# A change to a kernel

A Trainium2 kernel in Tile for eight cores. Each change is traced through the code before it is run; then its result is given, and at the end why.

## The inputs

From the reference program:

~~~python
D_MODEL = 2048
BATCH = 1
SEQ = 256
DEPTH = 2
N_MIXERS = 2
PLE_DIM = 256
CONV_K = 31
FFN_CONV_K = 3
D_FF = 5632
DIFF_HEAD_DIM = 128
DIFF_HEADS = D_MODEL // (2 * DIFF_HEAD_DIM)
Q_BLOCK = 128
N_CONV_LAYERS = (DEPTH + 1) // 2
N_ATTN_LAYERS = DEPTH // 2
RMS_EPS = 1e-6
LN_EPS = 1e-5
MASK_VALUE = -1e30
kernel_name = "hybrid_conformer_conv_diff_attn_convffn"
_drawn_inputs = setup_float32
def setup_float32(seed: int = 0) -> dict:
    key = jax.random.key(0)
    ks = jax.random.split(key, 32)
    D, F, dh = D_MODEL, D_FF, DIFF_HEAD_DIM
    na, nb = N_CONV_LAYERS, N_ATTN_LAYERS
    nrm = lambda k, shape, s: jax.random.normal(k, shape, jnp.float32) * s
    gain = lambda k, shape: 1.0 + 0.05 * jax.random.normal(k, shape, jnp.float32)
    return {
        "x": nrm(ks[0], (BATCH, SEQ, D), 1.0),
        "p": nrm(ks[1], (DEPTH, BATCH, SEQ, PLE_DIM), 1.0),
        "pre_mix_g": gain(ks[2], (DEPTH, D)),
        "post_mix_g": gain(ks[3], (DEPTH, D)),
        "conv_w_pw1": nrm(ks[4], (na, D, 2 * D), D ** -0.5),
        "conv_b_pw1": nrm(ks[5], (na, 2 * D), 0.02),
        "conv_w_dw": nrm(ks[6], (na, CONV_K, D), CONV_K ** -0.5),
        "conv_b_dw": nrm(ks[7], (na, D), 0.02),
        "conv_ln_g": gain(ks[8], (na, D)),
        "conv_ln_b": nrm(ks[9], (na, D), 0.02),
        "conv_w_pw2": nrm(ks[10], (na, D, D), D ** -0.5),
        "conv_b_pw2": nrm(ks[11], (na, D), 0.02),
        "attn_w_qkv": nrm(ks[12], (nb, D, 3 * D), D ** -0.5),
        "attn_lambda_q1": nrm(ks[13], (nb, dh), 0.1),
        "attn_lambda_k1": nrm(ks[14], (nb, dh), 0.1),
        "attn_lambda_q2": nrm(ks[15], (nb, dh), 0.1),
        "attn_lambda_k2": nrm(ks[16], (nb, dh), 0.1),
        "attn_subln_g": gain(ks[17], (nb, 2 * dh)),
        "attn_w_o": nrm(ks[18], (nb, D, D), D ** -0.5),
        "pre_ffn_g": gain(ks[19], (DEPTH, D)),
        "post_ffn_g": gain(ks[20], (DEPTH, D)),
        "ffn_w_in": nrm(ks[21], (DEPTH, D, 2 * F), D ** -0.5),
        "ffn_w_dw": nrm(ks[22], (DEPTH, FFN_CONV_K, 2 * F), FFN_CONV_K ** -0.5),
        "ffn_w_out": nrm(ks[23], (DEPTH, F, D), F ** -0.5),
        "ple_pre_g": gain(ks[24], (DEPTH, D)),
        "ple_w_gate": nrm(ks[25], (DEPTH, D, D), D ** -0.5),
        "ple_b_gate": nrm(ks[26], (DEPTH, D), 0.02),
        "ple_w_proj": nrm(ks[27], (DEPTH, PLE_DIM, D), PLE_DIM ** -0.5),
        "ple_post_g": gain(ks[28], (DEPTH, D)),
    }
def setup_float32(seed=0):
    import zlib
    import numpy as np
    out = dict(_drawn_inputs(seed))
    spreads = {}
    factors = {'attn_lambda_q1': 64.0,
     'attn_lambda_k1': 54.752,
     'attn_subln_g': 2.691,
     'ple_pre_g': 4.48,
     'ple_b_gate': 24.143,
     'attn_lambda_q2': 6.281,
     'attn_lambda_k2': 6.853}
    for name, (base, spread) in spreads.items():
        noise = np.random.default_rng([zlib.crc32(name.encode()), seed]).standard_normal(out[name].shape)
        drawn = base * np.exp(spread * noise) if base else spread * noise
        out[name] = __import__('jax').numpy.asarray(drawn.astype(out[name].dtype))
    for name, factor in factors.items():
        out[name] = (out[name] * factor).astype(out[name].dtype)
    return out
def setup_inputs():
    return {k: jnp.asarray(v).astype(jnp.bfloat16) for k, v in setup_float32(0).items()}
~~~

## The kernel

This version passes the check below. Parts that the changes do not touch are left out, as marked.

~~~python
import math
from concourse import mybir
import concourse.bass as bass
G = [list(range(8))]
X8 = ("core_a", "core_b", "hbm")
AF = mybir.ActivationFunctionType
OP = mybir.AluOpType
AX = mybir.AxisListType
BF = mybir.dt.bfloat16
FP = mybir.dt.float32
EPS = 1e-6
LN_EPS = 1e-5
KC = 16
LAMBDA_INIT = 0.8 - 0.6 * math.exp(-0.3 * 1)
def input_shard_spec():
    return {
        "conv_w_dw": (None, None, X8),
        "conv_b_dw": (None, X8),
        "conv_ln_g": (None, X8),
        "conv_ln_b": (None, X8),
        "conv_w_pw2": (None, X8, None),
        "attn_w_o": (None, X8, None),
        "ffn_w_out": (None, X8, None),
        "ple_w_gate": (None, None, X8),
        "ple_b_gate": (None, X8),
        "ple_w_proj": (None, None, X8),
    }
def kernel(tc, ins, outs):
    nc = tc.nc
    pid_s = nc.sync.partition_id()
    pid_a = nc.scalar.partition_id()
    out_d = outs[0]
    from contextlib import ExitStack
    with ExitStack() as es:
        const = es.enter_context(tc.sbuf_pool(name="const", bufs=1))
        w4 = es.enter_context(tc.sbuf_pool(name="w4", bufs=17))
        w5 = es.enter_context(tc.sbuf_pool(name="w5", bufs=11))
        gat = es.enter_context(tc.sbuf_pool(name="gat", bufs=2))
        wk = es.enter_context(tc.sbuf_pool(name="wk", bufs=2))
        sm = es.enter_context(tc.sbuf_pool(name="sm", bufs=2))
        ps_acc = es.enter_context(tc.psum_pool(name="psacc", bufs=4))
        ps_mm = es.enter_context(tc.psum_pool(name="psmm", bufs=2))
        ps_ch = es.enter_context(tc.psum_pool(name="psch", bufs=2))
        nc.scalar.preload_act_table_set("natural_log_exp_and_others")
        ident = const.tile([128, 128], BF, name="ident")
        nc.gpsimd.memset(ident[:], 0.0)
        nc.gpsimd.affine_select(out=ident[:], in_=ident[:], compare_op=OP.not_equal, fill=1.0, base=0,
                                pattern=[[-1, 128]], channel_multiplier=1)
        onesD = const.tile([128, 128], BF, name="onesD")
        nc.vector.memset(onesD[:], 1.0 / 2048)
        epsc = const.tile([128, 2], FP, name="epsc")
        nc.vector.memset(epsc[:, 0:1], EPS)
        nc.vector.memset(epsc[:, 1:2], LN_EPS)
        xrow = w4.tile([32, 2048], BF, tag="w4", name="xrow")
        set1 = w4.tile([128, 2048], BF, tag="w4", name="set1")
        set2 = w4.tile([128, 2048], BF, tag="w4", name="set2")
        xv = ins["x"][0].rearrange("(a b) d -> a b d", a=2)
        for hf in range(2):
            nc.sync.dma_start(out=xrow[hf * 16:(hf + 1) * 16, :], in_=xv[hf, bass.ds(pid_s * 16, 16), :])
        garow = [const.tile([96, 128], BF, name=f"garow{i}") for i in range(2)]
        gnames = ["pre_mix_g", "post_mix_g", "pre_ffn_g", "post_ffn_g", "ple_pre_g", "ple_post_g"]
        for i, n in enumerate(gnames):
            nc.scalar.dma_start(out=garow[i // 3][(i % 3) * 32:(i % 3) * 32 + 32, :],
                                in_=ins[n].rearrange("l (c p) -> (l c) p", p=128))
        lrow = const.tile([16, 128], BF, name="lrow")
        bp = ins["conv_b_pw1"]
        r2 = lambda ap: ap.rearrange("l (j p) -> (l j) p", p=128)
        nc.scalar.dma_start(out=lrow[0:2, :], in_=r2(bp[:, bass.ds(pid_a * 256, 256)]))
        nc.scalar.dma_start(out=lrow[2:4, :], in_=r2(bp[:, bass.ds(pid_a * 256 + 2048, 256)]))
        nc.gpsimd.dma_start(out=lrow[4:6, :], in_=r2(ins["conv_b_dw"]))
        nc.gpsimd.dma_start(out=lrow[6:8, :], in_=r2(ins["conv_ln_g"]))
        nc.gpsimd.dma_start(out=lrow[8:10, :], in_=r2(ins["conv_ln_b"]))
        nc.gpsimd.dma_start(out=lrow[10:14, :], in_=r2(ins["ple_b_gate"]))
        nc.gpsimd.dma_start(out=lrow[14:16, :], in_=r2(ins["attn_subln_g"]))
        b2row = const.tile([16, 128], BF, name="b2row")
        nc.gpsimd.dma_start(out=b2row[:], in_=ins["conv_b_pw2"].rearrange("l (c p) -> (l c) p", p=128))
        dwrow = set2[0:31, 1408:1664]
        nc.scalar.dma_start(out=dwrow, in_=ins["conv_w_dw"][0])
        fdrow = set2[0:6, 0:1408]
        fdv = ins["ffn_w_dw"].rearrange("l k f -> (l k) f")
        nc.scalar.dma_start(out=fdrow[:, 0:704], in_=fdv[:, bass.ds(pid_a * 704, 704)])
        nc.scalar.dma_start(out=fdrow[:, 704:768], in_=fdv[:, bass.ds(pid_a * 704 + 5632 + 640, 64)])
        nc.scalar.dma_start(out=fdrow[:, 768:1408], in_=fdv[:, bass.ds(pid_a * 704 + 5632, 640)])
        prow = set1[:, 0:1024].rearrange("p (a b) -> p a b", a=4)
        nc.scalar.dma_start(out=prow, in_=ins["p"].rearrange("l b (h t) d -> t (l b h) d", t=128))
        lamrow = set1[:, 1024:1536].rearrange("p (a b) -> p a b", a=4)
        for i, n in enumerate(["attn_lambda_q1", "attn_lambda_k1", "attn_lambda_q2", "attn_lambda_k2"]):
            nc.gpsimd.dma_start(out=lamrow[:, i, :], in_=ins[n][0].partition_broadcast(128))
        hist = []
        def wload(out, in_, pace=True):
            i = nc.sync.dma_start(out=out, in_=in_)
            if not pace:
                return
            if len(hist) >= 2:
                tc.add_manual_dep(i.ins, hist[-2].ins.name,
                                  mybir.DependencyInfo(mybir.DependencyClass.Sync, mybir.DependencyReason.DATA),
                                  reason="pace weight loads")
            hist.append(i)
        def cols(name, l, off, width, stepper=256):
            kper = 2048 // width
            ts = []
            src = ins[name][l].rearrange("(k p) f -> p k f", p=128)
            for u in range(KC // kper):
                t = w4.tile([128, kper, width], BF, tag="w4", name=f"{name}{l}_{off}_{u}")
                sl = src[:, u * kper:(u + 1) * kper, :]
                if stepper:
                    sl = sl[:, :, bass.ds(pid_s * stepper + off, width)]
                wload(t[:], sl)
                ts.append(t)
            return lambda k, a, b: ts[k // kper][:, k % kper, a:b]
        def rows(name, l, starts):
            ts = []
            for s in starts:
                t = w4.tile([128, 2048], BF, tag="w4", name=f"{name}{l}_{s}")
                wload(t[:], ins[name][l, s:s + 128, :])
                ts.append(t)
            return ts
        def load_win(l):
            ts = []
            src = ins["ffn_w_in"][l].rearrange("(k p) f -> p k f", p=128)
            for u in range(8):
                t = w5.tile([128, 2, 1408], BF, tag="w5", name=f"win{l}_{u}")
                for d, so, n in ((0, 0, 704), (704, 5632 + 640, 64), (768, 5632, 640)):
                    wload(t[:, :, d:d + n], src[:, 2 * u:2 * u + 2, bass.ds(pid_s * 704 + so, n)], pace=(n > 64))
                ts.append(t)
            return ts
        WOUT = [0, 128, 256, 384, 512, 576]
        pw1_src = ins["conv_w_pw1"][0].rearrange("(k p) f -> p k f", p=128)
        pw1 = []
        for u in range(4):
            t = w4.tile([128, 4, 512], BF, tag="w4", name=f"pw1_{u}")
            for h in range(2):
                wload(t[:, :, h * 256:(h + 1) * 256],
                      pw1_src[:, 4 * u:4 * u + 4, bass.ds(pid_s * 256 + h * 2048, 256)])
            pw1.append(t)
        wproj = const.tile([128, 2, 2, 256], BF, name="wproj")
        for l in range(2):
            wload(wproj[:, l, :, :], ins["ple_w_proj"][l].rearrange("(k p) f -> p k f", p=128))
        pw2 = rows("conv_w_pw2", 0, [0, 128])
        mask = const.tile([128, 256], FP, name="mask")
        nc.gpsimd.memset(mask[:], 0.0)
        nc.gpsimd.affine_select(out=mask[:, 128:256], in_=mask[:, 128:256], compare_op=OP.is_ge, fill=-1e30, base=0,
                                pattern=[[-1, 128]], channel_multiplier=1)
        ones256 = const.tile([128, 128], BF, name="ones256")
        nc.vector.memset(ones256[:], 1.0 / 256)
        onesF = const.tile([128, 16], FP, name="onesF")
        nc.vector.memset(onesF[:], 1.0)
        onesLN = const.tile([128, 128], FP, name="onesLN")
        nc.vector.memset(onesLN[:], 1.0 / (2048 * 16))
        msum = const.tile([128, 16], BF, name="msum")
        with nc.allow_low_precision(reason="0/1 selector"):
            nc.vector.tensor_reduce(out=msum[:], in_=ident[:].rearrange("p (r t) -> p t r", t=16), axis=AX.X, op=OP.add)
        pe = [0.0]
        def mm(out, lhsT, rhs, start=True, stop=True):
            n = 1
            for d in rhs.shape[1:]:
                n *= d
            pe[0] += max(27.0, n * 0.52) * (4 if rhs.dtype == FP else 1)
            nc.tensor.matmul(out, lhsT, rhs, start=start, stop=stop)
# ... lines 160 to 178 left out
        gv = const.tile([128, 6, 2, KC], FP, name="gv")
        pt = ps_ch.tile([128, 512], FP, tag="ch", name="pt")
        mm(pt[:, :32], garow[0][0:32, :], ident[0:32, 0:32])
        nc.vector.tensor_copy(gv[:, 0, :, :].rearrange("p b c -> p (b c)"), pt[:, :32])
        G_PREMIX, G_POSTMIX, G_PREFFN, G_POSTFFN, G_PLEPRE, G_PLEPOST = range(6)
        def recip1p(e):
            nc.vector.tensor_scalar_min(e, e, 1e18)
            nc.scalar.activation(e, e, AF.Ln, bias=1.0)
            nc.scalar.activation(e, e, AF.Exp, scale=-1.0)
        def sig_mul(out, e, x):
            recip1p(e)
            nc.vector.tensor_mul(out, x, e)
        hst = [const.tile([128, KC, 16], FP, name=f"hst{i}") for i in range(2)]
        def bc_t(ap):
            return ap[:, None, :].to_broadcast([128, KC, 16])
        def bc_c(ap):
            return ap[:, :, None].to_broadcast([128, KC, 16])
        def rstd_of(src, lag):
            sq = sm.tile([128, KC, 16], BF, tag="sq", name="sq")
            nc.scalar.activation(sq[:], src, AF.Square)
            st = ps_ch.tile([128, 512], FP, tag="ch", name="st")
            yield (lag, 0)
            for c in range(KC):
                mm(st[:, 0:16], onesD[:], sq[:, c, :], start=(c == 0), stop=(c == KC - 1))
            r = sm.tile([128, 16], FP, tag="rstd", name="r")
            nc.scalar.activation(r[:], st[:, 0:16], AF.Ln, bias=epsc[:, 0:1])
            nc.scalar.activation(r[:], r[:], AF.Exp, scale=-0.5)
            return r
        def prenorm_gather(hf, gi, l, lag=1700):
            h = hst[hf]
            hg = sm.tile([128, KC, 16], FP, tag="hg", name="hg")
            nc.vector.tensor_mul(hg[:], h[:], bc_c(gv[:, gi, l, :]))
            r = yield from rstd_of(h[:], lag)
            hn = sm.tile([128, KC, 16], BF, tag="hn", name="hn")
            nc.vector.tensor_mul(hn[:], hg[:], bc_t(r[:]))
            hT[hf] = gather(hn, hf)
        def gather(hn, hf):
            g = gat.tile([128, 8, KC, 16], BF, tag=f"g{hf}", name=f"g{hf}", bufs=1)
            with tc.collective(replica_groups=G, shared_outs=[g[:]], sems=1) as cc:
                inc = cc.remote_dma_broadcast_einops(g[:], hn[:], remote_sem=cc.sems[0], repeat="R p c t -> S p R c t")
                cc.wait_inc(cc.sems[0], inc, acquire=[g[:]])
            return g
        def postnorm(hf, y, gi, l, lag=500):
            h = hst[hf]
            yg = sm.tile([128, KC, 16], FP, tag="yg", name="yg")
            r = yield from rstd_of(y, lag)
            nc.vector.tensor_mul(yg[:], y, bc_c(gv[:, gi, l, :]))
            nc.vector.tensor_mul(yg[:], yg[:], bc_t(r[:]))
            nc.vector.tensor_add(h[:], h[:], yg[:])
        def reduce_tokens(hf, psb, bias=None):
            src = wk.tile([128, 2048], BF, tag="a2a_s", name="a2a_s")
# ... lines 230 to 234 left out
            rx = wk.tile([128, 2048], BF, tag="a2a_r", name="a2a_r")
# ... lines 236 to 240 left out
            yp = ps_ch.tile([128, 512], FP, tag="ch", name="yp")
# ... lines 242 to 246 left out
            yb = sm.tile([128, KC, 16], FP, tag="yb", name="yb")
            nc.vector.tensor_add(yb[:], y, bc_c(bias))
            return yb[:]
        hT = [None, None]
        A2A_LAG = 3400
        GATHER_LAG = 3500
        def stage0(hf):
            yp = ps_ch.tile([128, 512], FP, tag="ch", name="x0")
            for c in range(KC):
                mm(yp[:, c * 16:(c + 1) * 16], xrow[:, c * 128:(c + 1) * 128], ident[0:32, hf * 16:(hf + 1) * 16])
            nc.vector.tensor_copy(hst[hf][:].rearrange("p c t -> p (c t)"), yp[:, 0:256])
            yield from prenorm_gather(hf, G_PREMIX, 0, 900)
        dwc = const.tile([128, 2, 31], FP, name="dwc")
        diag = [w5.tile([128, 22, 128], BF, tag="w5", name=f"diag{i}") for i in range(3)]
        def diag_of(j, tap):
            i = j * 31 + tap
            return diag[i // 22][:, i % 22, :]
        lv = const.tile([128, 32], FP, name="lv")
        BA, BG, BDW, LNG, LNB, BGATE, SUBG, B2 = 0, 2, 4, 6, 8, 10, 14, 16
        lvh = const.tile([128, 16], FP, name="lvh")
        fdc = const.tile([128, 11, 6], FP, name="fdc")
        pT = const.tile([128, 2, 2, 256], BF, name="pT")
        projh = const.tile([128, 2, 2, 256], BF, name="projh")
        lam2 = const.tile([128, 2], FP, name="lam2")
        lame = const.tile([128, 2], FP, name="lame")
        lams = const.tile([128, 4], FP, name="lams")
        lt = const.tile([128, 3], FP, name="lt")
        win = wout = wgate = wq = wkk = wv = wo = None
        def load_rest():
            nonlocal win, wout, wgate, wq, wkk, wv, wo
            win = [load_win(0), None]
            wout = [rows("ffn_w_out", 0, WOUT), None]
            wgate = [cols("ple_w_gate", 0, 0, 256, 0), None]
            wq = cols("attn_w_qkv", 0, 0, 256)
            wkk = cols("attn_w_qkv", 0, 2048, 256)
            wv = cols("attn_w_qkv", 0, 4096, 256)
            wo = rows("attn_w_o", 0, [0, 128])
            win[1] = load_win(1)
            wout[1] = rows("ffn_w_out", 1, WOUT)
            wgate[1] = cols("ple_w_gate", 1, 0, 256, 0)
        def prep_small():
            pt = ps_ch.tile([128, 512], FP, tag="ch", name="pt")
            for j in range(2):
                mm(pt[:, j * 31:(j + 1) * 31], dwrow[:, j * 128:(j + 1) * 128], ident[0:31, 0:31])
            nc.vector.tensor_copy(dwc[:].rearrange("p a b -> p (a b)"), pt[:, 0:62])
            nc.gpsimd.affine_select(out=diag[0][:], in_=dwc[:, 0, 0:22, None].to_broadcast([128, 22, 128]), compare_op=OP.is_equal, fill=0.0,
                                    base=0, pattern=[[0, 22], [-1, 128]], channel_multiplier=1)
            nc.gpsimd.affine_select(out=diag[1][:], in_=dwc[:, :, :].rearrange("p a b -> p (a b)")[:, 22:44, None].to_broadcast([128, 22, 128]), compare_op=OP.is_equal, fill=0.0,
                                    base=0, pattern=[[0, 22], [-1, 128]], channel_multiplier=1)
            nc.gpsimd.affine_select(out=diag[2][:, 0:18, :], in_=dwc[:, 1, 13:31, None].to_broadcast([128, 18, 128]), compare_op=OP.is_equal, fill=0.0,
                                    base=0, pattern=[[0, 18], [-1, 128]], channel_multiplier=1)
            pt = ps_ch.tile([128, 512], FP, tag="ch", name="pt")
            mm(pt[:, :96], garow[0][:], ident[0:96, 0:96])
            mm(pt[:, 96:192], garow[1][:], ident[0:96, 0:96])
            nc.vector.tensor_copy(gv[:, 1:6, :, :].rearrange("p a b c -> p (a b c)"), pt[:, 32:192])
            pt = ps_ch.tile([128, 512], FP, tag="ch", name="pt")
            mm(pt[:, 0:16], lrow[:], ident[0:16, 0:16])
            mm(pt[:, 16:32], b2row[:], ident[0:16, 0:16])
            nc.vector.tensor_copy(lv[:], pt[:, 0:32])
            nc.vector.tensor_scalar_mul(lvh[:], lv[:, 0:16], -1.0)
            nc.vector.tensor_scalar_mul(lv[:, SUBG:SUBG + 2], lv[:, SUBG:SUBG + 2], 1.0 - LAMBDA_INIT)
        def prep_late():
            yield (15000, 1)
            pt = ps_ch.tile([128, 512], FP, tag="ch", name="pt")
# ... lines 311 to 315 left out
            for l in range(2):
                yield (0, 1)
                pt = ps_ch.tile([128, 512], FP, tag="ch", name="pt")
# ... lines 319 to 323 left out
                pt = ps_ch.tile([128, 512], FP, tag="ch", name="pt")
# ... lines 325 to 329 left out
            ltmp = wk.tile([128, 2, 128], FP, tag="t1k", bufs=4, name="ltmp")
# ... lines 331 to 341 left out
        u_g = const.tile([128, 2, 30 + 256], BF, name="u_g")
        nc.vector.memset(u_g[:, :, 0:30], 0.0)
        z = const.tile([128, 11, 2 + 256], BF, name="z")
        nc.vector.memset(z[:, :, 0:2], 0.0)
        def hk(g, k):
            return g[:, :, k, :]
        def pw1_glu(hf):
            ps = ps_mm.tile([128, 4, 128], FP, tag="mm", name="pw1ps")
            for c4 in (2, 3, 0, 1):
                yield (GATHER_LAG if c4 == 2 else 0, 2)
                for k in range(KC):
                    mm(ps[:, c4, :], pw1[k // 4][:, k % 4, c4 * 128:(c4 + 1) * 128], hk(hT[hf], k), start=(k == 0), stop=(k == KC - 1))
            for j in range(2):
                th = wk.tile([128, 128], FP, tag="t5", bufs=8, name="th")
                a2 = wk.tile([128, 128], FP, tag="t5", bufs=8, name="a2")
                nc.scalar.activation(th[:], ps[:, 2 + j, :], AF.Exp, bias=lvh[:, BG + j:BG + j + 1], scale=-1.0)
                nc.scalar.activation(a2[:], ps[:, j, :], AF.Identity, bias=lv[:, BA + j:BA + j + 1])
                sig_mul(u_g[:, j, 30 + hf * 128:30 + (hf + 1) * 128], th[:], a2[:])
        uc = [None, None]
        CONV_LAG = 2200
        lnx = [None, None]
        def conv31(hf):
            ps = ps_mm.tile([128, 4, 128], FP, tag="mm", name="cvps")
            u = wk.tile([128, 2, 2, 128], FP, tag="t2k", bufs=3, name="uc")
            for j in range(2):
                yield (CONV_LAG if j == 0 else 0, 1)
                for tap in range(31):
                    mm(ps[:, j, :], diag_of(j, tap), u_g[:, j, hf * 128 + tap:hf * 128 + tap + 128], start=(tap == 0), stop=(tap == 30))
                nc.scalar.activation(u[:, 0, j, :], ps[:, j, :], AF.Identity, bias=lv[:, BDW + j:BDW + j + 1])
            nc.vector.tensor_mul(u[:, 1, :, :], u[:, 0, :, :], u[:, 0, :, :])
            uc[hf] = u
            yield (1200, 0)
            st = ps_ch.tile([128, 512], FP, tag="ch", name="lnst")
            for j in range(2):
                mm(st[0:16, 0:256], onesF[:], u[:, :, j, :], start=(j == 0), stop=(j == 1))
            ss = wk.tile([16, 256], FP, tag="t1k", bufs=4, name="ss")
            nc.vector.tensor_copy(ss[:], st[0:16, 0:256])
            sr = wk.tile([128, 256], FP, tag="t1k", bufs=4, name="sr")
            with tc.collective(replica_groups=G, shared_outs=[sr[:]], sems=1) as cc:
                inc = cc.remote_dma_broadcast_einops(sr[:], ss[:], remote_sem=cc.sems[0], repeat="R p f -> S (R p) f")
                cc.wait_inc(cc.sems[0], inc, acquire=[sr[:]])
            lnx[hf] = sr
        def ln_pw2(hf):
            u = uc[hf]
            yield (2500, 0)
            st = ps_ch.tile([128, 512], FP, tag="ch", name="lnt")
            mm(st[:, 0:256], onesLN[:], lnx[hf][:])
            mu = st[:, 0:128]
            m = wk.tile([128, 3, 128], FP, tag="lnm", name="lnm")
            nc.vector.tensor_copy(m[:, 0, :], mu)
            nc.vector.tensor_mul(m[:, 1, :], m[:, 0, :], m[:, 0, :])
            nc.vector.tensor_sub(m[:, 2, :], st[:, 128:256], m[:, 1, :])
            nc.vector.tensor_scalar_max(m[:, 2, :], m[:, 2, :], 0.0)
            nc.scalar.activation(m[:, 2, :], m[:, 2, :], AF.Ln, bias=epsc[:, 1:2])
            nc.scalar.activation(m[:, 2, :], m[:, 2, :], AF.Exp, scale=-0.5)
            v = wk.tile([128, 2, 128], FP, tag="t1k", bufs=4, name="lnv")
            nc.vector.tensor_sub(v[:], u[:, 0, :, :], m[:, 0:1, :].to_broadcast([128, 2, 128]))
            nc.vector.tensor_mul(v[:], v[:], m[:, 2:3, :].to_broadcast([128, 2, 128]))
            s = wk.tile([128, 2, 128], BF, tag="t5", bufs=8, name="lns")
            for j in range(2):
                nc.scalar.activation(v[:, j, :], v[:, j, :], AF.Identity, bias=lv[:, LNB + j:LNB + j + 1], scale=lv[:, LNG + j:LNG + j + 1])
            e = wk.tile([128, 2, 128], FP, tag="t1k", bufs=4, name="lne")
            nc.scalar.activation(e[:], v[:], AF.Exp, scale=-1.0)
            sig_mul(s[:], e[:], v[:])
            return (yield from row_parallel([s[:, j, :] for j in range(2)], pw2, 5800, 1))
        def row_parallel(lhs, w, lag, prio, early=0):
            psb = [ps_acc.tile([128, 512], FP, tag="acc", name=f"acc{n}") for n in range(4)]
            for n in range(4):
                if early:
                    yield (300 if n == 0 else 0, prio)
                    for k in range(early):
                        mm(psb[n][:], lhs[k], w[k][:, n * 512:(n + 1) * 512], start=(k == 0), stop=False)
            for n in range(4):
                yield ((lag, prio) if n == 0 else (0, 0))
                for k in range(early, len(lhs)):
                    mm(psb[n][:], lhs[k], w[k][:, n * 512:(n + 1) * 512], start=(k == 0), stop=(k == len(lhs) - 1))
            return psb
        act = [const.tile([128, 6, 128], BF, name=f"act{i}") for i in range(2)]
        for hf in range(2):
            nc.vector.memset(act[hf][0:64, 5, :], 0.0)
        GROUPS = [[0, 5, 1, 6], [2, 7, 3, 8], [4, 9, 10]]
        def ffn(l, hf):
            g = hT[hf]
            for gi, grp in enumerate(GROUPS):
                ps = ps_mm.tile([128, 4, 128], FP, tag="mm", name="wips")
                for i, ct in enumerate(grp):
                    yield (GATHER_LAG if gi + i == 0 else 0, 3)
                    for k in range(KC):
                        w = win[l][k // 2]
                        if ct < 5:
                            lhs = w[:, k % 2, ct * 128:(ct + 1) * 128]
                        elif ct < 10:
                            lhs = w[:, k % 2, 768 + (ct - 5) * 128:768 + (ct - 4) * 128]
                        else:
                            lhs = w[:, k % 2, 640:768]
                        mm(ps[:, i, :], lhs, hk(g, k), start=(k == 0), stop=(k == KC - 1))
                n = len(grp)
                zo = gi * 4
                nc.scalar.activation(z[:, zo:zo + n, 2 + hf * 128:2 + (hf + 1) * 128], ps[:, 0:n, :], AF.Copy)
                acc = wk.tile([128, 4, 128], FP, tag="t2k", bufs=3, name="facc")
                for i, ct in enumerate(grp):
                    zz = z[:, zo + i, :]
                    o = hf * 128
                    wv3 = fdc[:, ct, l * 3:l * 3 + 3]
                    nc.vector.tensor_scalar_mul(acc[:, i, :], zz[:, o:o + 128], wv3[:, 0:1])
                    nc.vector.scalar_tensor_tensor(acc[:, i, :], zz[:, o + 1:o + 129], wv3[:, 1:2], acc[:, i, :], OP.mult, OP.add)
                    nc.vector.scalar_tensor_tensor(acc[:, i, :], zz[:, o + 2:o + 130], wv3[:, 2:3], acc[:, i, :], OP.mult, OP.add)
                sg = wk.tile([128, 2, 128], FP, tag="t1k", bufs=4, name="sg")
# ... lines 450 to 453 left out
                else:
                    sh = wk.tile([128, 128], FP, tag="t5", bufs=8, name="sh")
                    nc.scalar.activation(sg[:, 0, :], acc[:, 0, :], AF.Exp, scale=-1.0)
                    nc.scalar.activation(sg[64:128, 1, :], acc[0:64, 2, :], AF.Exp, scale=-1.0)
                    nc.scalar.activation(sh[64:128, :], acc[0:64, 2, :], AF.Copy)
                    nc.vector.tensor_mul(acc[:, 1, :], acc[:, 0, :], acc[:, 1, :])
                    sig_mul(act[hf][:, 4, :], sg[:, 0, :], acc[:, 1, :])
                    nc.vector.tensor_mul(sh[64:128, :], sh[64:128, :], acc[64:128, 2, :])
                    sig_mul(act[hf][64:128, 5, :], sg[64:128, 1, :], sh[64:128, :])
            return (yield from row_parallel([act[hf][:, k, :] for k in range(6)], wout[l], 1500, 2, early=4))
        def ple(l, hf):
            ps = ps_mm.tile([128, 4, 128], FP, tag="mm", name="plps")
            for j in range(2):
                yield (GATHER_LAG if j == 0 else 0, 1)
                for k in range(KC):
                    mm(ps[:, j, :], wgate[l](k, j * 128, (j + 1) * 128), hk(hT[hf], k), start=(k == 0), stop=(k == KC - 1))
            src = wk.tile([128, 8, 2, 16], BF, tag="t5", bufs=8, name="pl_s")
            for j in range(2):
                th = wk.tile([128, 128], FP, tag="t5", bufs=8, name="th")
                nc.scalar.activation(th[:], ps[:, j, :], AF.Exp, bias=lvh[:, BGATE + 2 * l + j:BGATE + 2 * l + j + 1], scale=-1.0)
                recip1p(th[:])
                nc.vector.tensor_mul(src[:, :, j, :], projh[:, l, j, hf * 128:(hf + 1) * 128].rearrange("p (s t) -> p s t", t=16),
                                        th[:].rearrange("p (s t) -> p s t", t=16))
            rx = wk.tile([128, 8, 32], BF, tag="t5", bufs=8, name="pl_r")
            with tc.collective(replica_groups=G, shared_outs=[rx[:]], sems=1) as cc:
                inc = cc.remote_dma_broadcast_einops(rx[:], src[:].rearrange("p s j t -> p s (j t)"), remote_sem=cc.sems[0],
                                                     rearrange="R p S f -> S p R f")
                cc.wait_inc(cc.sems[0], inc, acquire=[rx[:]])
            return rx[:].rearrange("p r (j t) -> p (r j) t", t=16)
        qT = const.tile([128, 2, 256], BF, name="qT")
        kT = const.tile([128, 2, 256], BF, name="kT")
        vt = const.tile([128, 2, 256], BF, name="vt")
        scale = 128 ** -0.5
        def qkv(hf):
            ps = ps_mm.tile([128, 4, 128], FP, tag="mm", name="qkps")
            for c in range(4):
                w = wq if c < 2 else wkk
                yield (GATHER_LAG if c == 0 else 0, 2)
                for k in range(KC):
                    mm(ps[:, c, :], w(k, (c % 2) * 128, (c % 2 + 1) * 128), hk(hT[hf], k), start=(k == 0), stop=(k == KC - 1))
            sl = slice(hf * 128, (hf + 1) * 128)
            nc.vector.tensor_copy(qT[:, :, sl], ps[:, 0:2, :])
            nc.scalar.activation(kT[:, :, sl], ps[:, 2:4, :], AF.Copy)
            pv = ps_mm.tile([128, 4, 128], FP, tag="mm", name="vps")
            pvv = pv[:].rearrange("p a b -> p (a b)")
            for j in range(2):
                yield (0, 2)
                for k in range(KC):
                    mm(pv[:, j, :], wv(k, j * 128, (j + 1) * 128), hk(hT[hf], k), start=(k == 0), stop=(k == KC - 1))
            vT = wk.tile([128, 2, 128], BF, tag="t5", bufs=8, name="vT")
            nc.scalar.activation(vT[:], pv[:, 0:2, :], AF.Copy)
            yield (800, 1)
            for j in range(2):
                mm(pv[:, 2 + j, :], vT[:, j, :], ident[:])
            nc.vector.tensor_copy(vt[:, hf, :], pvv[:, 256:512])
        def attend(hf):
            nk = hf + 1
            kw = nk * 128
            ps = ps_mm.tile([128, 2, 256], FP, tag="mm", name="scps")
# ... lines 513 to 515 left out
            s = wk.tile([128, 2, 256], FP, tag="t2k", bufs=3, name="s")
            nc.vector.tensor_add(s[:, :, 0:kw], ps[:, :, 0:kw], mask[:, None, 256 - kw:256].to_broadcast([128, 2, kw]))
            mx = wk.tile([128, 2], FP, tag="mx", name="mx")
            nc.vector.tensor_reduce(out=mx[:], in_=s[:, :, 0:kw], axis=AX.X, op=OP.max)
            nc.vector.tensor_scalar_mul(mx[:], mx[:], -scale)
            sm_ = wk.tile([128, 2], FP, tag="smx", name="smx")
            for c in range(2):
                nc.scalar.activation(s[:, c, 0:kw], s[:, c, 0:kw], AF.Exp, bias=mx[:, c:c + 1], scale=scale, accum_out=sm_[:, c:c + 1])
            rc = wk.tile([128, 2], FP, tag="rc", name="rc")
# ... lines 525 to 527 left out
            wt = wk.tile([128, 256], BF, tag="t5", bufs=8, name="wt")
            nc.vector.scalar_tensor_tensor(wt[:, 0:kw], s[:, 0, 0:kw], rc[:, 0:1], s[:, 1, 0:kw], OP.mult, OP.add)
            yield (4100, 0)
            tp = ps_mm.tile([128, 4, 128], FP, tag="mm", name="tps")
            for b in range(nk):
                mm(tp[:, b, :], wt[:, b * 128:(b + 1) * 128], ident[:])
            wT = wk.tile([128, 2, 128], BF, tag="t5", bufs=8, name="wT")
            nc.vector.tensor_copy(wT[:, 0:nk, :], tp[:, 0:nk, :])
            yield (500, 0)
            op_ = ps_mm.tile([128, 4, 128], FP, tag="mm", name="ops")
# ... lines 538 to 540 left out
            sq = wk.tile([128, 2, 128], BF, tag="t5", bufs=8, name="osq")
            nc.scalar.activation(sq[:], op_[:, 0:2, :], AF.Square)
            yield (500, 0)
            st = ps_ch.tile([128, 512], FP, tag="ch", name="ost")
            for j in range(2):
                mm(st[:, 0:128], ones256[:], sq[:, j, :], start=(j == 0), stop=(j == 1))
            r = wk.tile([128, 128], FP, tag="t5", bufs=8, name="orstd")
            nc.scalar.activation(r[:], st[:, 0:128], AF.Ln, bias=lams[:, 3:4])
            nc.scalar.activation(r[:], r[:], AF.Exp, scale=-0.5)
            oT = wk.tile([128, 2, 128], BF, tag="t5", bufs=8, name="oT")
# ... lines 551 to 553 left out
        done = set()
        def until(key):
            while key not in done:
                yield (300, 9)
        def chain(hf, psb, gpost, lpost, gpre, lpre, bias=None):
            y = yield from reduce_tokens(hf, psb, bias=bias)
            yield from postnorm(hf, y, gpost, lpost)
            yield from prenorm_gather(hf, gpre, lpre)
        def ffn_ple(l, hf):
            psb = yield from ffn(l, hf)
            done.add(("ffn", l, hf))
            yield from chain(hf, psb, G_POSTFFN, l, G_PLEPRE, l)
            y = yield from ple(l, hf)
            yield from postnorm(hf, y, G_PLEPOST, l, 4400)
        def final(hf):
            ho = sm.tile([128, KC, 16], BF, tag="hn", name="ho")
            nc.vector.tensor_copy(ho[:], hst[hf][:])
            yield (1900, 0)
            ob = wk.tile([16, 2048], BF, tag="a2a_s", bufs=2, name="ob")
            for n in range(4):
                ps = ps_acc.tile([128, 512], FP, tag="acc", name="fin")
# ... lines 575 to 580 left out
            rx = wk.tile([128, 2048], BF, tag="a2a_r", name="a2a_f")
            with tc.collective(replica_groups=G, shared_outs=[rx[:]], sems=1) as cc:
                inc = cc.remote_dma_broadcast_einops(rx[:], ob[:], remote_sem=cc.sems[0], repeat="R a f -> S (R a) f")
                cc.wait_inc(cc.sems[0], inc, acquire=[rx[:]])
            nc.sync.dma_start(out=out_d[0, hf * 128:(hf + 1) * 128, :], in_=rx[:])
        def half(hf):
            yield (0, hf)
            yield from stage0(hf)
            if hf == 0:
                prep_small()
                load_rest()
            yield from pw1_glu(hf)
            yield from conv31(hf)
            psb = yield from ln_pw2(hf)
            yield from chain(hf, psb, G_POSTMIX, 0, G_PREFFN, 0, bias=lv[:, B2:B2 + 16])
            if hf:
                yield from until(("ffn", 0, 0))
            yield from ffn_ple(0, hf)
            yield from prenorm_gather(hf, G_PREMIX, 1)
            yield from qkv(hf)
            psb = yield from attend(hf)
            yield from chain(hf, psb, G_POSTMIX, 1, G_PREFFN, 1)
            if hf:
                yield from until(("ffn", 1, 0))
# ... lines 605 to 609 left out
~~~

## The check

Each version is built for the chip and then run in the instruction-level simulator with its race detector on. The run must end, and the outputs must be finite and agree with the reference within bounds. A version can fail by a data race, a semaphore race, a deadlock, NaN or inf, wrong values, a read of memory that it has not written, or a refusal by the build. The simulator fills memory that was never written with NaN and refuses most reads of bytes that still belong to an earlier tile. Tile gives a tile its slot at its first write; tiles of one tag take their slots in the order in which the code first writes them, while other ready work may be reordered; a deadlock over slots is found when the kernel is built. The race detector takes semaphore waits and drains, with what follows from them, as order. Queue order serves between TensorE's matmuls and transposes, except in the row-tile case below; on another engine it does not order a compute instruction's write after an earlier compute instruction's read, whatever the distance. It also counts as data races, when nothing orders them, two engines on one PSUM bank and 32-partition quadrant, reads included; two matmuls from different row tiles of one tiling mode into one bank and quadrant; and two Pool instructions in which different Q7 cores both read or both write the same 16 partitions, the cores being counted from each operand's start partition. A wait on an engine's compute instruction covers its earlier compute instructions. Most reads of SBUF or PSUM bytes last written under another tensor's name are refused, padding included.

## Change 1, to the kernel above

~~~diff
--- before.py
+++ after.py
@@ -33,8 +33,7 @@
     from contextlib import ExitStack
     with ExitStack() as es:
         const = es.enter_context(tc.sbuf_pool(name="const", bufs=1))
-        w4 = es.enter_context(tc.sbuf_pool(name="w4", bufs=17))
-        w5 = es.enter_context(tc.sbuf_pool(name="w5", bufs=11))
+        w8 = es.enter_context(tc.sbuf_pool(name="w8", bufs=16))
         gat = es.enter_context(tc.sbuf_pool(name="gat", bufs=2))
         wk = es.enter_context(tc.sbuf_pool(name="wk", bufs=2))
         sm = es.enter_context(tc.sbuf_pool(name="sm", bufs=2))
@@ -51,41 +50,33 @@
         epsc = const.tile([128, 2], FP, name="epsc")
         nc.vector.memset(epsc[:, 0:1], EPS)
         nc.vector.memset(epsc[:, 1:2], LN_EPS)
-        xrow = w4.tile([32, 2048], BF, tag="w4", name="xrow")
-        set1 = w4.tile([128, 2048], BF, tag="w4", name="set1")
-        set2 = w4.tile([128, 2048], BF, tag="w4", name="set2")
+        def unit(name, shape=None):
+            return w8.tile([128] + (shape or [4096]), BF, tag="w8", name=name)
+        init1 = unit("init1")
+        init2 = unit("init2")
+        xrow = init1[0:32, 0:2048]
+        prow = init1[:, 2048:3072].rearrange("p (a b) -> p a b", a=4)
+        lamrow = init1[:, 3072:3584].rearrange("p (a b) -> p a b", a=4)
+        dwrow = init2[0:31, 0:256]
+        fdrow = init2[0:6, 256:1664]
         xv = ins["x"][0].rearrange("(a b) d -> a b d", a=2)
         for hf in range(2):
             nc.sync.dma_start(out=xrow[hf * 16:(hf + 1) * 16, :], in_=xv[hf, bass.ds(pid_s * 16, 16), :])
         garow = [const.tile([96, 128], BF, name=f"garow{i}") for i in range(2)]
         gnames = ["pre_mix_g", "post_mix_g", "pre_ffn_g", "post_ffn_g", "ple_pre_g", "ple_post_g"]
-        for i, n in enumerate(gnames):
+        def load_gain(i):
             nc.scalar.dma_start(out=garow[i // 3][(i % 3) * 32:(i % 3) * 32 + 32, :],
-                                in_=ins[n].rearrange("l (c p) -> (l c) p", p=128))
+                                in_=ins[gnames[i]].rearrange("l (c p) -> (l c) p", p=128))
+        load_gain(0)
+        nc.scalar.dma_start(out=dwrow, in_=ins["conv_w_dw"][0])
         lrow = const.tile([16, 128], BF, name="lrow")
-        bp = ins["conv_b_pw1"]
+        b2row = const.tile([16, 128], BF, name="b2row")
         r2 = lambda ap: ap.rearrange("l (j p) -> (l j) p", p=128)
-        nc.scalar.dma_start(out=lrow[0:2, :], in_=r2(bp[:, bass.ds(pid_a * 256, 256)]))
-        nc.scalar.dma_start(out=lrow[2:4, :], in_=r2(bp[:, bass.ds(pid_a * 256 + 2048, 256)]))
         nc.gpsimd.dma_start(out=lrow[4:6, :], in_=r2(ins["conv_b_dw"]))
         nc.gpsimd.dma_start(out=lrow[6:8, :], in_=r2(ins["conv_ln_g"]))
         nc.gpsimd.dma_start(out=lrow[8:10, :], in_=r2(ins["conv_ln_b"]))
         nc.gpsimd.dma_start(out=lrow[10:14, :], in_=r2(ins["ple_b_gate"]))
         nc.gpsimd.dma_start(out=lrow[14:16, :], in_=r2(ins["attn_subln_g"]))
-        b2row = const.tile([16, 128], BF, name="b2row")
-        nc.gpsimd.dma_start(out=b2row[:], in_=ins["conv_b_pw2"].rearrange("l (c p) -> (l c) p", p=128))
-        dwrow = set2[0:31, 1408:1664]
-        nc.scalar.dma_start(out=dwrow, in_=ins["conv_w_dw"][0])
-        fdrow = set2[0:6, 0:1408]
-        fdv = ins["ffn_w_dw"].rearrange("l k f -> (l k) f")
-        nc.scalar.dma_start(out=fdrow[:, 0:704], in_=fdv[:, bass.ds(pid_a * 704, 704)])
-        nc.scalar.dma_start(out=fdrow[:, 704:768], in_=fdv[:, bass.ds(pid_a * 704 + 5632 + 640, 64)])
-        nc.scalar.dma_start(out=fdrow[:, 768:1408], in_=fdv[:, bass.ds(pid_a * 704 + 5632, 640)])
-        prow = set1[:, 0:1024].rearrange("p (a b) -> p a b", a=4)
-        nc.scalar.dma_start(out=prow, in_=ins["p"].rearrange("l b (h t) d -> t (l b h) d", t=128))
-        lamrow = set1[:, 1024:1536].rearrange("p (a b) -> p a b", a=4)
-        for i, n in enumerate(["attn_lambda_q1", "attn_lambda_k1", "attn_lambda_q2", "attn_lambda_k2"]):
-            nc.gpsimd.dma_start(out=lamrow[:, i, :], in_=ins[n][0].partition_broadcast(128))
         hist = []
         def wload(out, in_, pace=True):
             i = nc.sync.dma_start(out=out, in_=in_)
@@ -96,47 +87,57 @@
                                   mybir.DependencyInfo(mybir.DependencyClass.Sync, mybir.DependencyReason.DATA),
                                   reason="pace weight loads")
             hist.append(i)
-        def cols(name, l, off, width, stepper=256):
-            kper = 2048 // width
-            ts = []
+        def cols(name, l, off, width, stepper, parts=2):
+            t = unit(f"{name}{l}_{off}", [KC, width])
             src = ins[name][l].rearrange("(k p) f -> p k f", p=128)
-            for u in range(KC // kper):
-                t = w4.tile([128, kper, width], BF, tag="w4", name=f"{name}{l}_{off}_{u}")
-                sl = src[:, u * kper:(u + 1) * kper, :]
-                if stepper:
-                    sl = sl[:, :, bass.ds(pid_s * stepper + off, width)]
-                wload(t[:], sl)
-                ts.append(t)
-            return lambda k, a, b: ts[k // kper][:, k % kper, a:b]
+            kp = KC // parts
+            for u in range(parts):
+                sl = src[:, u * kp:(u + 1) * kp, :]
+                sl = sl[:, :, bass.ds(pid_s * stepper + off, width)] if stepper else sl[:, :, off:off + width]
+                wload(t[:, u * kp:(u + 1) * kp, :], sl)
+            return t
         def rows(name, l, starts):
             ts = []
-            for s in starts:
-                t = w4.tile([128, 2048], BF, tag="w4", name=f"{name}{l}_{s}")
-                wload(t[:], ins[name][l, s:s + 128, :])
-                ts.append(t)
+            for i, st in enumerate(starts):
+                if i % 2 == 0:
+                    t = unit(f"{name}{l}_{st}", [2, 2048])
+                wload(t[:, i % 2, :], ins[name][l, st:st + 128, :])
+                ts.append(t[:, i % 2, :])
             return ts
         def load_win(l):
-            ts = []
+            ts = [cols("ffn_w_in", l, o, 256, 704) for o in (0, 5632, 256, 5632 + 256)]
+            t = unit(f"win{l}_4", [KC, 256])
             src = ins["ffn_w_in"][l].rearrange("(k p) f -> p k f", p=128)
-            for u in range(8):
-                t = w5.tile([128, 2, 1408], BF, tag="w5", name=f"win{l}_{u}")
-                for d, so, n in ((0, 0, 704), (704, 5632 + 640, 64), (768, 5632, 640)):
-                    wload(t[:, :, d:d + n], src[:, 2 * u:2 * u + 2, bass.ds(pid_s * 704 + so, n)], pace=(n > 64))
-                ts.append(t)
+            for u in range(2):
+                for d, so, n in ((0, 512, 192), (192, 5632 + 640, 64)):
+                    wload(t[:, 8 * u:8 * u + 8, d:d + n], src[:, 8 * u:8 * u + 8, bass.ds(pid_s * 704 + so, n)])
+            ts.append(t)
+            ts.append(cols("ffn_w_in", l, 5632 + 512, 128, 704))
             return ts
         WOUT = [0, 128, 256, 384, 512, 576]
         pw1_src = ins["conv_w_pw1"][0].rearrange("(k p) f -> p k f", p=128)
-        pw1 = []
+        pw1 = [unit(f"pw1_{h}", [KC, 256]) for h in range(2)]
         for u in range(4):
-            t = w4.tile([128, 4, 512], BF, tag="w4", name=f"pw1_{u}")
             for h in range(2):
-                wload(t[:, :, h * 256:(h + 1) * 256],
+                wload(pw1[h][:, 4 * u:4 * u + 4, :],
                       pw1_src[:, 4 * u:4 * u + 4, bass.ds(pid_s * 256 + h * 2048, 256)])
-            pw1.append(t)
+        bp = ins["conv_b_pw1"]
+        for h in range(2):
+            nc.sync.dma_start(out=lrow[2 * h:2 * h + 2, :], in_=r2(bp[:, bass.ds(pid_s * 256 + h * 2048, 256)]))
         wproj = const.tile([128, 2, 2, 256], BF, name="wproj")
+        pw2 = rows("conv_w_pw2", 0, [0, 128])
         for l in range(2):
             wload(wproj[:, l, :, :], ins["ple_w_proj"][l].rearrange("(k p) f -> p k f", p=128))
-        pw2 = rows("conv_w_pw2", 0, [0, 128])
+        def load_late():
+            nc.scalar.dma_start(out=b2row[:], in_=ins["conv_b_pw2"].rearrange("l (c p) -> (l c) p", p=128))
+            for i in range(1, 6):
+                load_gain(i)
+            fdv = ins["ffn_w_dw"].rearrange("l k f -> (l k) f")
+            for d, so, n in ((0, 0, 704), (704, 5632 + 640, 64), (768, 5632, 640)):
+                nc.sync.dma_start(out=fdrow[:, d:d + n], in_=fdv[:, bass.ds(pid_s * 704 + so, n)])
+            nc.scalar.dma_start(out=prow, in_=ins["p"].rearrange("l b (h t) d -> t (l b h) d", t=128))
+            for i, n in enumerate(["attn_lambda_q1", "attn_lambda_k1", "attn_lambda_q2", "attn_lambda_k2"]):
+                nc.scalar.dma_start(out=lamrow[:, i, :], in_=ins[n][0].partition_broadcast(128))
         mask = const.tile([128, 256], FP, name="mask")
         nc.gpsimd.memset(mask[:], 0.0)
         nc.gpsimd.affine_select(out=mask[:, 128:256], in_=mask[:, 128:256], compare_op=OP.is_ge, fill=-1e30, base=0,
@@ -257,10 +258,9 @@
             nc.vector.tensor_copy(hst[hf][:].rearrange("p c t -> p (c t)"), yp[:, 0:256])
             yield from prenorm_gather(hf, G_PREMIX, 0, 900)
         dwc = const.tile([128, 2, 31], FP, name="dwc")
-        diag = [w5.tile([128, 22, 128], BF, tag="w5", name=f"diag{i}") for i in range(3)]
+        diag = [unit(f"diag{j}", [32, 128]) for j in range(2)]
         def diag_of(j, tap):
-            i = j * 31 + tap
-            return diag[i // 22][:, i % 22, :]
+            return diag[j][:, tap, :]
         lv = const.tile([128, 32], FP, name="lv")
         BA, BG, BDW, LNG, LNB, BGATE, SUBG, B2 = 0, 2, 4, 6, 8, 10, 14, 16
         lvh = const.tile([128, 16], FP, name="lvh")
@@ -277,9 +277,9 @@
             win = [load_win(0), None]
             wout = [rows("ffn_w_out", 0, WOUT), None]
             wgate = [cols("ple_w_gate", 0, 0, 256, 0), None]
-            wq = cols("attn_w_qkv", 0, 0, 256)
-            wkk = cols("attn_w_qkv", 0, 2048, 256)
-            wv = cols("attn_w_qkv", 0, 4096, 256)
+            wq = cols("attn_w_qkv", 0, 0, 256, 256)
+            wkk = cols("attn_w_qkv", 0, 2048, 256, 256)
+            wv = cols("attn_w_qkv", 0, 4096, 256, 256)
             wo = rows("attn_w_o", 0, [0, 128])
             win[1] = load_win(1)
             wout[1] = rows("ffn_w_out", 1, WOUT)
@@ -289,12 +289,10 @@
             for j in range(2):
                 mm(pt[:, j * 31:(j + 1) * 31], dwrow[:, j * 128:(j + 1) * 128], ident[0:31, 0:31])
             nc.vector.tensor_copy(dwc[:].rearrange("p a b -> p (a b)"), pt[:, 0:62])
-            nc.gpsimd.affine_select(out=diag[0][:], in_=dwc[:, 0, 0:22, None].to_broadcast([128, 22, 128]), compare_op=OP.is_equal, fill=0.0,
-                                    base=0, pattern=[[0, 22], [-1, 128]], channel_multiplier=1)
-            nc.gpsimd.affine_select(out=diag[1][:], in_=dwc[:, :, :].rearrange("p a b -> p (a b)")[:, 22:44, None].to_broadcast([128, 22, 128]), compare_op=OP.is_equal, fill=0.0,
-                                    base=0, pattern=[[0, 22], [-1, 128]], channel_multiplier=1)
-            nc.gpsimd.affine_select(out=diag[2][:, 0:18, :], in_=dwc[:, 1, 13:31, None].to_broadcast([128, 18, 128]), compare_op=OP.is_equal, fill=0.0,
-                                    base=0, pattern=[[0, 18], [-1, 128]], channel_multiplier=1)
+            for j in range(2):
+                nc.gpsimd.affine_select(out=diag[j][:, 0:31, :], in_=dwc[:, j, :, None].to_broadcast([128, 31, 128]), compare_op=OP.is_equal,
+                                        fill=0.0, base=0, pattern=[[0, 31], [-1, 128]], channel_multiplier=1)
+        def prep_vec():
             pt = ps_ch.tile([128, 512], FP, tag="ch", name="pt")
             mm(pt[:, :96], garow[0][:], ident[0:96, 0:96])
             mm(pt[:, 96:192], garow[1][:], ident[0:96, 0:96])
@@ -346,16 +344,27 @@
         def hk(g, k):
             return g[:, :, k, :]
         def pw1_glu(hf):
-            ps = ps_mm.tile([128, 4, 128], FP, tag="mm", name="pw1ps")
-            for c4 in (2, 3, 0, 1):
-                yield (GATHER_LAG if c4 == 2 else 0, 2)
-                for k in range(KC):
-                    mm(ps[:, c4, :], pw1[k // 4][:, k % 4, c4 * 128:(c4 + 1) * 128], hk(hT[hf], k), start=(k == 0), stop=(k == KC - 1))
+            if hf == 0:
+                psb = [ps_acc.tile([128, 512], FP, tag="acc", name=f"pw1a{n}") for n in range(4)]
+                ps = [b[:, 0:128] for b in psb]
+                kgroups, cgroups = [range(4 * q, 4 * q + 4) for q in range(4)], [(0, 1, 2, 3)]
+            else:
+                psb = ps_mm.tile([128, 4, 128], FP, tag="mm", name="pw1ps")
+                ps = [psb[:, n, :] for n in range(4)]
+                kgroups, cgroups = [range(KC)], [(c,) for c in (2, 3, 0, 1)]
+            first = True
+            for ks in kgroups:
+                for cg in cgroups:
+                    yield (GATHER_LAG if first else (1500 if hf == 0 else 0), 2 if hf else 0)
+                    first = False
+                    for c4 in cg:
+                        for k in ks:
+                            mm(ps[c4], pw1[c4 // 2][:, k, (c4 % 2) * 128:(c4 % 2 + 1) * 128], hk(hT[hf], k), start=(k == 0), stop=(k == KC - 1))
             for j in range(2):
                 th = wk.tile([128, 128], FP, tag="t5", bufs=8, name="th")
                 a2 = wk.tile([128, 128], FP, tag="t5", bufs=8, name="a2")
-                nc.scalar.activation(th[:], ps[:, 2 + j, :], AF.Exp, bias=lvh[:, BG + j:BG + j + 1], scale=-1.0)
-                nc.scalar.activation(a2[:], ps[:, j, :], AF.Identity, bias=lv[:, BA + j:BA + j + 1])
+                nc.scalar.activation(th[:], ps[2 + j], AF.Exp, bias=lvh[:, BG + j:BG + j + 1], scale=-1.0)
+                nc.scalar.activation(a2[:], ps[j], AF.Identity, bias=lv[:, BA + j:BA + j + 1])
                 sig_mul(u_g[:, j, 30 + hf * 128:30 + (hf + 1) * 128], th[:], a2[:])
         uc = [None, None]
         CONV_LAG = 2200
@@ -427,13 +436,11 @@
                 for i, ct in enumerate(grp):
                     yield (GATHER_LAG if gi + i == 0 else 0, 3)
                     for k in range(KC):
-                        w = win[l][k // 2]
-                        if ct < 5:
-                            lhs = w[:, k % 2, ct * 128:(ct + 1) * 128]
-                        elif ct < 10:
-                            lhs = w[:, k % 2, 768 + (ct - 5) * 128:768 + (ct - 4) * 128]
+                        if ct == 10:
+                            lhs = win[l][4][:, k, 128:256]
                         else:
-                            lhs = w[:, k % 2, 640:768]
+                            j = ct % 5
+                            lhs = win[l][2 * (j // 2) + ct // 5][:, k, (j % 2) * 128:(j % 2 + 1) * 128]
                         mm(ps[:, i, :], lhs, hk(g, k), start=(k == 0), stop=(k == KC - 1))
                 n = len(grp)
                 zo = gi * 4
@@ -466,7 +473,7 @@
             for j in range(2):
                 yield (GATHER_LAG if j == 0 else 0, 1)
                 for k in range(KC):
-                    mm(ps[:, j, :], wgate[l](k, j * 128, (j + 1) * 128), hk(hT[hf], k), start=(k == 0), stop=(k == KC - 1))
+                    mm(ps[:, j, :], wgate[l][:, k, j * 128:(j + 1) * 128], hk(hT[hf], k), start=(k == 0), stop=(k == KC - 1))
             src = wk.tile([128, 8, 2, 16], BF, tag="t5", bufs=8, name="pl_s")
             for j in range(2):
                 th = wk.tile([128, 128], FP, tag="t5", bufs=8, name="th")
@@ -490,7 +497,7 @@
                 w = wq if c < 2 else wkk
                 yield (GATHER_LAG if c == 0 else 0, 2)
                 for k in range(KC):
-                    mm(ps[:, c, :], w(k, (c % 2) * 128, (c % 2 + 1) * 128), hk(hT[hf], k), start=(k == 0), stop=(k == KC - 1))
+                    mm(ps[:, c, :], w[:, k, (c % 2) * 128:(c % 2 + 1) * 128], hk(hT[hf], k), start=(k == 0), stop=(k == KC - 1))
             sl = slice(hf * 128, (hf + 1) * 128)
             nc.vector.tensor_copy(qT[:, :, sl], ps[:, 0:2, :])
             nc.scalar.activation(kT[:, :, sl], ps[:, 2:4, :], AF.Copy)
@@ -499,7 +506,7 @@
             for j in range(2):
                 yield (0, 2)
                 for k in range(KC):
-                    mm(pv[:, j, :], wv(k, j * 128, (j + 1) * 128), hk(hT[hf], k), start=(k == 0), stop=(k == KC - 1))
+                    mm(pv[:, j, :], wv[:, k, j * 128:(j + 1) * 128], hk(hT[hf], k), start=(k == 0), stop=(k == KC - 1))
             vT = wk.tile([128, 2, 128], BF, tag="t5", bufs=8, name="vT")
             nc.scalar.activation(vT[:], pv[:, 0:2, :], AF.Copy)
             yield (800, 1)
@@ -588,8 +595,14 @@
             yield from stage0(hf)
             if hf == 0:
                 prep_small()
+                load_late()
+                prep_vec()
                 load_rest()
             yield from pw1_glu(hf)
+            if hf:
+                yield from until(("glu", 0))
+            else:
+                done.add(("glu", 0))
             yield from conv31(hf)
             psb = yield from ln_pw2(hf)
             yield from chain(hf, psb, G_POSTMIX, 0, G_PREFFN, 0, bias=lv[:, B2:B2 + 16])
~~~

### Trace

1. The hunks in order.
 - Pools: `w4` (17) and `w5` (11) become `w8`, 16 slots, one tag.
 - Setup: `xrow`, `prow`, `lamrow` become slices of `init1`; `dwrow`, `fdrow` slices of `init2`. Several loads leave the top.
 - Loaders: `cols`, `rows`, `load_win` write 4096-element units; `pw1` becomes two tiles; `lrow[0:4]` loads on sync; `load_late` is new.
 - `diag`: two tiles of [32, 128] per partition, 31 taps written; `prep_small` is split, giving `prep_vec`.
 - `pw1_glu`: half 0 uses four `acc` banks and k groups of four.
 - `ffn`, `ple`, `qkv`: new weight indices.
 - `half`: calls `load_late` and `prep_vec`, and adds the `("glu", 0)` gate.

2. Space. Before, 17 × 4096 + 11 × 5632 = 69632 + 61952 = 131584 bytes per partition. After, 16 × 8192 = 131072. Units [16,256], [2,2048], [32,128] are all 4096 bf16 elements, 8192 bytes; `cols(..., 128, 704)` has 2048 elements and fits the larger slot. The pool shrinks by 512 bytes.

3. Slots of `w8`, by first write: `init1` 1, `init2` 2, `pw1_0` 3, `pw1_1` 4, `pw2` 5, `diag0` 6, `diag1` 7, `win0` 8–13, `wout0` 14–16. Tile 17 is `wgate[0]`, so it waits for a release. Can that close a cycle? `init1` is read by both `stage0` calls and, through `prow` and `lamrow`, by preparation code whose bodies in `prep_late` are partly left out. The inputs shown for it (`wproj`, `init1`, `init2`) come from loads issued before tile 17, and `wproj` sits in `const`. Nothing printed makes them depend on `wgate`.
 Next, `wq`, `wkk`, `wv` and `wo` need four more; with the one for `wgate[0]` these five come from seven releases: `init1`, `init2`, the two `pw1` tiles after `pw1_glu(1)`, `diag0` and `diag1` after `conv31(1)`, and `pw2` after `ln_pw2(1)`. None of those consumers needs `wq` to `wo`: half 1 up to `ln_pw2` uses only earlier tiles. `win[1]` needs six: the two left of those seven and four of `win0` (after `ffn(0,1)`). `wout[1]` takes the other two and one of `wout0`; `wgate[1]` takes another `wout0`. `ffn(0,1)` waits only for `ffn(0,0)`, which uses tiles 8–16. No cycle. The pacing dependence points to `hist[-2]`, always an earlier load.

4. Do late loads have writers before readers? `garow[0][0:32]` is loaded by `load_gain(0)` before the first `gv` matmul. `load_late` issues gains 1–5 and `b2row`; `prep_vec`, called after it, reads all 96 rows of both `garow` tiles, `lrow` and `b2row`. `lrow` rows 0–3 come from sync at setup, rows 4–15 from gpsimd. Every row is covered.
 `fdrow`, `prow` and `lamrow` are now written after `stage0(0)`. Could `prep_late` be traced first? Its first action is `yield (15000, 1)`, against half 0's printed lag of 900 at priority 0. The scheduling lines of `run` are left out; the printed lags put `load_late` far ahead. Likewise half 1's use of `lvh` comes after its own gather and `GATHER_LAG`, while `prep_vec` runs in the same resume as half 0's gather.

5. Bytes inside the shared tiles. `init1`: 0–2048 `xrow`, 2048–3072 `prow`, 3072–3584 `lamrow`. `init2`: 0–256 `dwrow`, 256–1664 `fdrow`. These are disjoint, so `prow` landing while `stage0(1)` reads `xrow` touches other bytes. Reads of the printed slices stay inside what was written, under the same tile name.

6. `diag`. The old list held 62 taps as 22 + 22 + 18; tap i = j × 31 + tap. The new `diag[j][:, 0:31, :]` takes `dwc[:, j, :]`, pattern `[[0, 31], [-1, 128]]`. First tap (0,0), middle (0,30), last (1,30) map to written blocks; block 31 is never read. The operands are SBUF for Pool, which is legal.

7. `pw1_glu(0)`. Banks: `acc` 4, `mm` 2, `ch` 2, eight in all as before. Trip one writes c4 = 0..3 with k = 0..3, `start` only at k = 0; later trips add k = 4..7, 8..11, 12..15, `stop` at 15. Four groups are open together: does one `start` clear another's bits? The Trainium skill's PSUM page says a first matmul clears flags over its whole 2 KiB bank on the quadrants written. Each group has its own [128, 512] fp32 tile, exactly one bank, so no group clears another. In half 1 all four share a bank but run one after another, each complete before the next starts; cleared flags leave finished data alone.
 Weights: `pw1[c4 // 2]`, column `(c4 % 2) * 128`: c4 = 0,1 value columns, 2,3 gate columns, as in the old 512-wide tile. `ps[2 + j]` and `ps[j]` match gate and value.
 The next `acc` user is `ln_pw2`. Half 1 cannot reach it until `done.add(("glu", 0))`, which follows the four banks' reads in the trace. So no later `acc` first write sits between the four.

8. The gate also matters for data: `conv31(1)` starts at column 128 of `u_g`, whose half 0 part ends at 158. It now must follow half 0's writes in the trace. `pw1_glu(0)` does not wait on half 1, so `until` ends.

9. `ffn` indices. List: 0 at 0, 1 at 5632, 2 at 256, 3 at 5888, 4 = 512..703 plus 5632+640..703, 5 at 6144. ct 0 reads tile 0 first half; ct 3 reads tile 2 second half (384); ct 4 reads tile 4 columns 0:128 (512); ct 5 reads tile 1; ct 8 tile 3 second half (5632+384); ct 9 tile 5 (5632+512); ct 10 reads tile 4 columns 128:256, that is 640..703 then 5632+640..703. All equal the old columns. The last core ends at 4928 + 6144 + 128 = 11200, inside 11264.

10. `rows` pairs starts, so `WOUT` gives three tiles and six [128, 2048] views; `row_parallel` slices them the same way. `wgate` with stepper 0 takes 0:256 of its sharded 256 columns. `wq`, `wkk`, `wv` keep offsets 0, 2048, 4096 with step 256.

11. Moved DMAs: `lamrow` and `b2row` go from gpsimd to scalar. Is a feature lost? The DMA page ties casting and accumulation to the software path; these are bf16 copies, and a broadcast source may repeat. The hardware queue serves them.

12. Weighing. No fault was found. The riskiest new access is the four concurrently open `pw1a` groups, closed by one full-bank tile each; next is the release that `wgate` waits for, closed by the printed readers needing only earlier loads. Left-out lines of `prep_late` and `run` hold the remaining doubt. The forecast is a pass.

Verdict before the run: it passes the check (chance of passing: 82 in 100).

### Result

The version passed the check.

## Why change 1 passed

A near version read memory that it had not written, or went out of bounds:

~~~text
concourse.bass_interp.WorkerFailure: Worker process crashed during simulation: 1 (exit code 1), 2 (exit code 1), 3 (exit code 1), 4 (exit code 1), 5 (exit code 1), 6 (exit code 1), 7 (exit code 1), 8 (exit code 1)
Worker 1 raised RuntimeError: Attempt to read data for sbuf tensor u_g_197 (id: 39) accessed memory that's partially uninitialized
(The other workers' errors are in this exception's `raised`, and on stderr.)
~~~

From that version to this one:

~~~diff
--- before.py
+++ after.py
@@ -600,4 +600,8 @@
                 load_rest()
             yield from pw1_glu(hf)
+            if hf:
+                yield from until(("glu", 0))
+            else:
+                done.add(("glu", 0))
             yield from conv31(hf)
             psb = yield from ln_pw2(hf)
~~~

The place most easily broken is the order in which the two halves are traced. `conv31(hf)` reads `u_g[:, j, hf * 128 + tap:hf * 128 + tap + 128]`. For half 1, taps 0 to 29 reach into columns 128 to 157, which half 0's `sig_mul` writes (columns 30 to 157). Half 0 of `pw1_glu` now yields four times, with lags `GATHER_LAG` and then 1500 three times; half 1 also yields four times, but with 0 after its first lag. Half 1 can therefore reach `conv31(1)` before half 0's generator has emitted its `sig_mul`.

Tile derives a dependence only from accesses already traced, so a reader emitted before its writer gets no wait. The deciding rule comes from the code and the message: the simulator refuses bytes not yet written. `yield from until(("glu", 0))` holds half 1's convolution until `done.add(("glu", 0))`, which stands after half 0's writes.

The near version differs only in those four lines and stops with `u_g_197` "partially uninitialized". That fits columns 128 to 157 missing; the message names the tensor, not the columns, so this is likely.

The four open accumulation groups are safe separately: each `pw1a` tile fills its own 2 KiB bank.

On a chip. No chip run of this version is shown, and a pass in the simulator leaves that open.

The trace in hindsight. The forecast was right. Step 8 decided it: it names the column 128 start, the 158 end and the gate; the near run confirms that the gate is needed. Step 7 says the next `acc` user "is `ln_pw2`"; its psb comes through `row_parallel`, so this holds.

Step 3's claim "No cycle" is settled by the pass, as is step 4's order, which rested on the left-out `run` and `prep_late`; step 3 leaned on `prep_late` too.

Step 9's bound is false: the last core's farthest slice is the 64 columns of tile 4, which end at 4928 + 5632 + 640 + 64 = 11264, not at 11200. That is exactly the width of the weight, so the slice is still inside.

To carry over. When a change adds yields or lags to one of several interleaved generators, check every buffer range one generator reads from another, and find the line that makes the writer be traced first.
